# A change to a kernel

A Trainium2 kernel in Tile. Each change is traced through the code before it is run; then its result is given, and at the end why.

## The inputs

From the reference program:

~~~python
D_MODEL = 1024
BATCH = 1
SEQ = 512
DEPTH = 2
N_MIXERS = 2
EPS = 1e-6
A_EXPAND = 2
A_WIDTH = A_EXPAND * D_MODEL
A_CHUNK = 128
A_HEADS = 16
A_HEAD_DIM = A_WIDTH // A_HEADS
B_GROUPS = ((128, 1), (512, 4), (2048, 16))
B_N_GROUPS = len(B_GROUPS)
B_HEADS = 16
B_HEAD_DIM = 64
B_WIDTH = B_HEADS * B_HEAD_DIM
B_QKV = B_N_GROUPS * 3 * B_WIDTH
B_TOTAL_HEADS = B_N_GROUPS * B_HEADS
REL_BUCKETS = 32
REL_EXACT = 8
REL_MAX_DISTANCE = 1024
N_A_LAYERS = (DEPTH + 1) // 2
N_B_LAYERS = DEPTH // 2
NEG_INF = -1e30
N_MEM = 256
N_A_LAYERS_2 = DEPTH // 2
N_B_LAYERS_2 = DEPTH - N_A_LAYERS_2
QBLOCK = 128
TOK_HEADS = 12
HEAD_DIM = 64
MEM_HEADS = 4
MEM_HEAD_DIM = 64
TOK_WIDTH = TOK_HEADS * HEAD_DIM
MEM_WIDTH = MEM_HEADS * MEM_HEAD_DIM
MIX_WIDTH = TOK_WIDTH + MEM_WIDTH
MLA_Q_RANK = 256
MLA_KV_RANK = 128
MLA_NOPE = 64
MLA_ROPE = 32
MLA_V = HEAD_DIM
ROPE_THETA = 10000.0
MLA_IN = MLA_Q_RANK + MLA_KV_RANK + MLA_ROPE + MEM_WIDTH
NSA_GROUPS = 2
NSA_BRANCHES = 3
def setup_inputs(seed=0):
    out = dict(first_inputs(seed))
    for name, value in second_inputs(seed + 1).items():
        if name != "x":
            out[name + "_2"] = value
    return out
def setup_inputs(seed=0):
    import zlib
    import numpy as np
    out = dict(_drawn_inputs(seed))
    spreads = {}
    factors = {'mla_q_norm_g_2': 8.0,
     'mla_kv_norm_g_2': 8.0,
     'cmp_pos_2': 5.051,
     'cmp_b1_2': 28.338,
     'mem_2': 2.824,
     'w_mem_kv_2': 2.788}
    for name, (base, spread) in spreads.items():
        noise = np.random.default_rng([zlib.crc32(name.encode()), seed]).standard_normal(out[name].shape)
        drawn = base * np.exp(spread * noise) if base else spread * noise
        out[name] = __import__('jax').numpy.asarray(drawn.astype(out[name].dtype))
    for name, factor in factors.items():
        out[name] = (out[name] * factor).astype(out[name].dtype)
    return out
~~~

## The kernel

This version passes the check below. Parts that the changes do not touch are left out, as marked.

~~~python
import math
from contextlib import ExitStack
import numpy as np
import concourse.bass as bass
import concourse.tile as tile
from concourse import mybir
from concourse._compat import with_exitstack
from concourse.masks import make_identity
F32 = mybir.dt.float32
F32R = mybir.dt.float32r
I32 = mybir.dt.int32
AF = mybir.ActivationFunctionType
ALU = mybir.AluOpType
AX = mybir.AxisListType
NEG = -1e30
ALPHA = 4.0 ** 0.25
VL = 896
FF = 2816
NFC = FF // 128
@with_exitstack
def tile_model(ctx: ExitStack, tc: tile.TileContext, a: dict, out: bass.AP, upto: int = 99):
    nc = tc.nc
    cp = ctx.enter_context(tc.tile_pool(name="cp", bufs=1))
    wp = ctx.enter_context(tc.tile_pool(name="wp", bufs=4))
    sp = ctx.enter_context(tc.tile_pool(name="sp", bufs=1))
    pp = ctx.enter_context(tc.tile_pool(name="pp", bufs=2, space=bass.MemoryType.PSUM))
    dp = ctx.enter_context(tc.tile_pool(name="dp", bufs=1, space=bass.MemoryType.DRAM))
    seq = [0]
    pend = []
    def flush():
        while pend:
            pend.pop(0)()
    def nm(s):
        seq[0] += 1
        return f"{s}_{seq[0]}"
    def slab(shape, dt=F32, n="s4"):
        return sp.tile(list(shape), dt, tag="s4", bufs=26, name=nm(n))
    def pslab(shape, dt=F32, n="p4"):
        return sp.tile(list(shape), dt, tag="p4", bufs=11, name=nm(n))
    def t2(shape=(128, 512), dt=F32, n="t2"):
        return sp.tile(list(shape), dt, tag="t2", bufs=8, name=nm(n))
    def sm(shape=(128, 16), dt=F32, n="sm"):
        return sp.tile(list(shape), dt, tag="sm", bufs=16, name=nm(n))
    def ps(tag):
        return pp.tile([128, 512], F32, tag=tag, name=nm(tag))
    def f(t):
        return t.bitcast(F32)
    mm = nc.tensor.matmul
    act = nc.scalar.activation
    tt = nc.vector.tensor_tensor
    ts = nc.vector.tensor_scalar
    stt = nc.vector.scalar_tensor_tensor
    ident = cp.tile([128, 128], F32, name="ident")
    make_identity(nc, ident)
    flip = [0]
    def evac(dst, src, scale=None):
        flip[0] ^= 1
        if flip[0]:
            act(dst, src, AF.Copy, scale=1.0 if scale is None else scale)
        elif scale is None:
            nc.vector.tensor_copy(dst, src)
        else:
            ts(dst, src, scale, None, ALU.mult)
    def split(dst_hi, dst_lo, src):
        act(dst_hi, src, AF.Copy)
        tt(dst_lo, src, f(dst_hi), ALU.subtract)
    def wblk(src, n=1024, late=False):
        raw = wp.tile([128, 1024], F32, tag="wr", bufs=2, name=nm("wr"))[:, :n]
        if late:
            hi, lo = (pslab([128, 1024], F32R, "wt")[:, :n] for _ in range(2))
        else:
            hi, lo = (wp.tile([128, 1024], F32R, tag=g, name=nm(g))[:, :n] for g in ("wh", "wl"))
        nc.sync.dma_start(raw, src)
        act(hi, raw, AF.Copy)
        tt(lo, raw, f(hi), ALU.subtract)
        return hi, lo
    def rsqrt(v, n):
        t = sm((128, n), n="rt")
        r = sm((128, n), n="rr")
        y = sm((128, n), n="ry")
        ts(t.bitcast(I32), v.bitcast(I32), 1, None, ALU.logical_shift_right)
        ts(r.bitcast(I32), t.bitcast(I32), -1, 0x5F3759DF, ALU.mult, ALU.add)
        ts(y, v, -0.5, None, ALU.mult)
        for _ in range(3):
            if n == 1:
                stt(t, r, r, y, ALU.mult, ALU.mult)
            else:
                tt(t, r, r, ALU.mult)
                tt(t, t, y, ALU.mult)
            stt(r, t, 1.5, r, ALU.add, ALU.mult)
        return r
    def bcast(src, n=1024, pool=None):
        t = (pool or slab)([128, 1024], n="bc")[:, :n]
        nc.gpsimd.dma_start(t, src.partition_broadcast(128))
        return t
    class XT:
        def __init__(self, nk, ncol=512):
            per = 1024 // ncol
            self.per, self.ncol, self.nk = per, ncol, nk
            self.h = [slab([128, per, ncol], F32R, "xh") for _ in range(nk // per)]
            self.l = [slab([128, per, ncol], F32R, "xl") for _ in range(nk // per)]
        def __call__(self, k):
            j, r = divmod(k, self.per)
            return self.h[j][:, r, :], self.l[j][:, r, :]
        def fill(self, t, src):
            per = self.per
            for j in range(self.nk // 4):
                p = ps("pc" if j % 2 == 0 else "pd")
                for c in range(4):
                    nc.tensor.transpose(p[:, 128 * c : 128 * c + 128], src[:, 128 * (4 * j + c) : 128 * (4 * j + c) + 128], ident)
                pv = p.rearrange("p (c q) -> p c q", c=4)
                for c in range(0, 4, per):
                    i = (4 * j + c) // per
                    split(self.h[i][:, :, 128 * t : 128 * t + 128], self.l[i][:, :, 128 * t : 128 * t + 128], pv[:, c : c + per])
    class YT:
        def __init__(self, nk, np4=0, claim=False):
            self.np4 = np4
            self.s = {}
            if claim:
                for k in range(nk):
                    self.slot(k)
                    nc.gpsimd.tensor_copy(self.s[k][0:1, 0, 0:2], ident[0:1, 0:2])
        def slot(self, k):
            if k not in self.s:
                self.s[k] = (pslab if k < self.np4 else slab)([128, 2, 512], F32R, "yt")
            s = self.s[k]
            return s[:, 0, :], s[:, 1, :]
        def __call__(self, k):
            return self.slot(k)
    def passes(A, B):
        return ((A[0], B[0]), (A[0], B[1]), (A[1], B[0]))
    def tproj(p, w, xT, nk=8, c0=0, c1=512, wcol=128, m=128):
        n, last = 0, 3 * nk - 1
        for k in range(nk):
            wk = tuple(v[:, k * wcol : k * wcol + m] for v in w)
            xk = tuple(v[:, c0:c1] for v in xT(k))
            for l, r in passes(wk, xk):
                mm(p[:m, c0:c1], l, r, start=n == 0, stop=n == last)
                n += 1
    def nproj(yT, nk, wsrc, consume, tail=4):
        nb = nk // 2
        tail = min(tail, nb)
        for half in range(2):
            tags = ("pc", "pc", "pd", "pd") if half == 0 else ("pa", "pa", "pb", "pb")
            acc = [ps(tags[t]) for t in range(4)]
            def step(w, b, t):
                for kk in range(2):
                    k = 2 * b + kk
                    yk = tuple(v[:, 128 * t : 128 * t + 128] for v in yT(k))
                    wk = tuple(v[:, 512 * kk : 512 * kk + 512] for v in w)
                    for i, (l, r) in enumerate(passes(yk, wk)):
                        mm(acc[t], l, r, start=k == 0 and i == 0, stop=k == nk - 1 and i == 2)
            nt = tail if half == 1 else 0
            for b in range(nb - nt):
                w = wblk(wsrc[half, b])
                for t in range(4):
                    step(w, b, t)
            if nt:
                ws = [wblk(wsrc[half, b], late=True) for b in range(nb - nt, nb)]
            for t in range(4):
                if nt:
                    for i, b in enumerate(range(nb - nt, nb)):
                        step(ws[i], b, t)
                flush()
                consume(half, t, acc[t])
    X = [None] * 4
    def new_x():
        for t in range(4):
            X[t] = slab([128, 1024], n="x")
    new_x()
    def dump():
        for t in range(4):
            nc.sync.dma_start(out[0, 128 * t : 128 * t + 128, :], X[t])
    def sumsq(src, n):
        s = sm((128, 1), n="ss")
        j = t2((128, n), n="junk")
        act(j, src, AF.Square, accum_out=s)
        return s
    def pre_norm(t, g, hT):
        s = sm((128, 2), n="ss2")
        for h in range(2):
            j = t2(n="junk")
            act(j, X[t][:, 512 * h : 512 * h + 512], AF.Square, accum_out=s[:, h : h + 1])
        v = sm((128, 1), n="v")
        tt(v, s[:, 0:1], s[:, 1:2], ALU.add)
        ts(v, v, 1.0 / 1024, 1e-6, ALU.mult, ALU.add)
        r = rsqrt(v, 1)
        h_ = pslab([128, 1024], n="h")
        stt(h_, X[t], r, g, ALU.mult, ALU.mult)
        pend.append(lambda: hT.fill(t, h_))
    rb = cp.tile([32, 48], F32, name="rb")
    nc.gpsimd.dma_start(rb, a["rel_bias"])
    vrep = dp.tile([16, 128, VL], F32, name="vrep")
    def make_bias():
# ... lines 195 to 200 left out
            p = ps("pd")
            mm(p[:16, :n], rb[:, 16 * g : 16 * g + 16], oh[:, o : o + n], start=True, stop=True)
            tt(vec[:, o : o + n], p[:16, :n], msk[:, o : o + n], ALU.add)
        vd = dp.tile([16, VL], F32, name="vd")
# ... lines 205 to 209 left out
    def mem_load():
        ms = [pslab([128, 1024], n="mem") for _ in range(2)]
        for t in range(2):
            nc.sync.dma_start(ms[t], a["mem"][128 * t : 128 * t + 128, :])
        return ms
    def mem_T(ms):
        mT = XT(8, 256)
        for t in range(2):
            mT.fill(t, ms[t])
        return mT
    def mem_kv(L, mT):
        kd = dp.tile([128, 2, 256], F32, name=f"memk{L}")
        vd = dp.tile([128, 2, 256], F32, name=f"memv{L}")
# ... lines 223 to 225 left out
            p = ps("pa")
# ... lines 227 to 232 left out
            p = ps("pb")
# ... lines 234 to 243 left out
    def post_rms(acc, ss, t, g, nxt):
        v = sm((128, 1), n="v")
        tt(v, ss[:, 0:1], ss[:, 1:2], ALU.add)
        ts(v, v, 1.0 / 1024, 1e-6, ALU.mult, ALU.add)
        r = rsqrt(v, 1)
        for h in range(2):
            u = t2(n="u")
            stt(u, acc[h], r, g[:, 512 * h : 512 * h + 512], ALU.mult, ALU.mult)
            nc.gpsimd.tensor_tensor(X[t][:, 512 * h : 512 * h + 512], X[t][:, 512 * h : 512 * h + 512], u, ALU.add)
        if nxt:
            nxt(t)
    def rms_consumer(g, nxt):
        st = {}
        def consume(half, t, p):
            if half == 0:
                st[t] = (sm((128, 2), n="pss"), [None, None])
            j = t2(n="junk")
            act(j, p, AF.Square, accum_out=st[t][0][:, half : half + 1])
            st[t][1][half] = p
            if half == 1:
                post_rms(st[t][1], st[t][0], t, g, nxt)
        return consume
    def gmlp(hT, nxt):
# ... lines 267 to 271 left out
        stats = sp.tile([128, 4, 8, 6], F32, tag="st", bufs=1, name="gst")
# ... lines 273 to 275 left out
                p = ps("pa" if t % 2 else "pb")
# ... lines 277 to 295 left out
        def vnorm(j):
            for t in range(4):
                o = vg[j][:, t, :]
                c = 256 * (j % 4)
                stt(o, o, mvs[t][:, 0:1], gb[2 * (j // 4)][:, c : c + 256], ALU.subtract, ALU.mult)
                stt(o, o, rs[t], gb[2 * (j // 4) + 1][:, c : c + 256], ALU.mult, ALU.add)
        yT = YT(16, 7)
        for d in range(16):
            pu, pg = ps("pa"), ps("pb")
# ... lines 305 to 317 left out
            pq = ps("pc")
# ... lines 319 to 328 left out
    def dilated(hT, nxt):
# ... lines 330 to 336 left out
        yT = YT(8)
        for q4 in range(4):
            V = [pslab([128, 4, 256], n="V") for _ in range(3)]
# ... lines 340 to 342 left out
                    p = ps("pa" if b % 2 else "pb")
# ... lines 344 to 356 left out
            for hp in (2 * q4, 2 * q4 + 1):
# ... lines 358 to 360 left out
                    p = ps("pa")
# ... lines 362 to 371 left out
                po = ps("pb")
                for e in range(2):
                    hd = 2 * hp + e
                    R = slice(64 * e, 64 * e + 64)
# ... lines 376 to 383 left out
                    P = [Ph[t // 2][:, t % 2] for t in range(4)]
# ... lines 385 to 392 left out
                        sc = ps("pc")
# ... lines 394 to 411 left out
                    PT = []
                    for blk in range(4):
                        p = ps("pd")
# ... lines 415 to 432 left out
    def ln_consumer(L, i, scale, nxt):
        g = bcast(a["ln_g"][L, i])
        b = bcast(a["ln_b"][L, i])
        st = {}
        def consume(half, t, p):
            if half == 0:
                st[t] = sm((128, 12), n="lst")
            xs = X[t][:, 512 * half : 512 * half + 512]
            if scale is None:
                tt(xs, p, xs, ALU.add)
            else:
                stt(xs, p, scale, xs, ALU.mult, ALU.add)
            nc.vector.bn_stats(st[t][:, 6 * half : 6 * half + 6], xs)
            if half == 1:
                mv = sm((128, 2), n="mv")
                nc.vector.bn_aggr(mv, st[t].rearrange("p (a b) -> p a b", a=2))
                v = sm((128, 1), n="v")
                ts(v, mv[:, 1:2], 1e-5, None, ALU.add)
                r = rsqrt(v, 1)
                stt(X[t][:, :512], X[t][:, :512], mv[:, 0:1], g[:, :512], ALU.subtract, ALU.mult)
                stt(X[t][:, :512], X[t][:, :512], r, b[:, :512], ALU.mult, ALU.add)
                stt(X[t][:, 512:], X[t][:, 512:], mv[:, 0:1], g[:, 512:], ALU.subtract, ALU.mult)
                stt(X[t][:, 512:], X[t][:, 512:], r, b[:, 512:], ALU.mult, ALU.add)
                nxt(t)
        return consume
    def scale_x():
        for t in range(4):
            nc.gpsimd.tensor_scalar(X[t], X[t], ALPHA, None, ALU.mult)
    def next_T():
        box = []
        def nxt(t):
            if not box:
                box.append(XT(8))
            pend.append(lambda: box[0].fill(t, X[t]))
        return box, nxt
    def ffn(L, i, xT, nxt):
        yT = YT(NFC, 11)
        w0 = 2
        def fin(j, pg, pu):
            s = t2(n="sl")
            act(s, pg, AF.Silu)
            tt(s, s, pu, ALU.mult)
            split(*yT.slot(j), s)
        wsrc = a["ffn_gu"][L, i]
        pr = [(ps("pa"), ps("pb")) for _ in range(w0)]
# ... lines 478 to 486 left out
        for j in range(w0, NFC):
            pg, pu = ps("pa"), ps("pb")
            tproj(pg, wblk(wsrc[2 * j]), xT)
            tproj(pu, wblk(wsrc[2 * j + 1]), xT)
            fin(j, pg, pu)
        nproj(yT, NFC, a["ffn_down"][L, i], ln_consumer(L, 0 if i == 0 else 2, 0.5, nxt))
    class Causal:
        def __init__(self, b=None):
            self.a = pslab([128, 896], n="Pa")
            self.b = t2((128, 384), n="Pb") if b is None else b
        def __getitem__(self, t):
            return (self.b[:, 0:128], self.b[:, 128:384], self.a[:, 0:384], self.a[:, 384:896])[t]
    def causal_pt(P):
        PT = []
        for js in ((0,), (1,), (2, 3)):
            p = ps("pd")
            o = 0
            cols = {}
            for j in js:
                cols[j] = (o, 512 - 128 * j)
                for t in range(j, 4):
                    nc.tensor.transpose(p[:, o : o + 128], P[t][:, 128 * j : 128 * j + 128], ident)
                    o += 128
            s = t2(n="pt")
            evac(s[:, :o], p[:, :o])
            for j in js:
                PT.append(s[:, cols[j][0] : cols[j][0] + cols[j][1]])
        return PT
    def mem_attn(L, qm, yT, k0):
        kd, vd = memkv[L]
        mk = t2((128, 2, 256), n="mk")
        mv = t2((128, 2, 256), n="mv")
        nc.gpsimd.dma_start(mk, kd)
        nc.gpsimd.dma_start(mv, vd)
        for c in range(2):
            po = ps("pb")
            for e in range(2):
                R = slice(64 * e, 64 * e + 64)
                P = pslab([128, 4, 256], n="Pm")
                nmx = sm((128, 4), n="nmx")
                den = sm((128, 4), n="den")
                for tp in range(2):
                    sc = ps("pc")
                    for i in range(2):
                        t = 2 * tp + i
                        mm(sc[:, 256 * i : 256 * i + 256], qm[R, c, 128 * t : 128 * t + 128], mk[R, c, :], start=True, stop=True)
                    nc.vector.tensor_reduce(nmx[:, 2 * tp : 2 * tp + 2], sc.rearrange("p (t k) -> p t k", t=2), AX.X, ALU.max, negate=True)
                    for i in range(2):
                        t = 2 * tp + i
                        act(P[:, t], sc[:, 256 * i : 256 * i + 256], AF.Exp, bias=nmx[:, t : t + 1], accum_out=den[:, t : t + 1])
                nc.vector.reciprocal(den, den)
                for t in range(4):
                    ts(P[:, t], P[:, t], den[:, t : t + 1], None, ALU.mult)
                for j in range(2):
                    p = ps("pd")
                    for t in range(4):
                        nc.tensor.transpose(p[:, 128 * t : 128 * t + 128], P[:, t, 128 * j : 128 * j + 128], ident)
                    s = t2(n="pt")
                    evac(s, p)
                    mm(po[R, :], mv[:, j, 128 * c + 64 * e : 128 * c + 64 * e + 64], s, start=j == 0, stop=j == 1)
            split(*yT.slot(k0 + c), po)
    def causal_scores(P, fill, bias, scale):
        mx = sm((128, 4), n="mx")
        den = sm((128, 4), n="den")
        for t in range(4):
            nk = 128 * t + 128
            sc = ps("pc" if t % 2 else "pa")
            fill(sc, t, nk)
            nc.vector.tensor_tensor_reduce(P[t], sc[:, :nk], bias[:, 512 - nk :], 1.0, -3e38, ALU.add, ALU.max, mx[:, t : t + 1])
        ts(mx, mx, -scale, None, ALU.mult)
        for t in range(4):
            act(P[t], P[t], AF.Exp, bias=mx[:, t : t + 1], scale=scale, accum_out=den[:, t : t + 1])
        ts(den, den, 1e-30, None, ALU.max)
        nc.vector.reciprocal(den, den)
        return den
    def mla(xT, nxt):
        SC = 96.0 ** -0.5
        mrq = slab([128, 2, 512], n="mrq")
        mask, rq = mrq[:, 0], mrq[:, 1]
        nc.gpsimd.dma_start(mask, a["c_causal"])
        nc.gpsimd.dma_start(rq, a["c_ropeq"])
        rk = sp.tile([128, 4, 2, 32], F32, tag="st", bufs=1, name="rk")
        nc.gpsimd.dma_start(rk, a["c_ropek"])
        gq = sm((128, 3), n="gq")
        nc.gpsimd.dma_start(gq, a["mla_g"])
        acc = [ps("pa" if t < 2 else "pb") for t in range(4)]
        ws = [wblk(a["mla_in"][b], 896) for b in range(4)]
        for t in range(4):
            if t == 3:
                flush()
            n = 0
            for b in range(4):
                for kk in range(2):
                    xk = tuple(v[:, 128 * t : 128 * t + 128] for v in xT(2 * b + kk))
                    wk = tuple(v[:, 448 * kk : 448 * kk + 448] for v in ws[b])
                    for l, r in passes(xk, wk):
                        mm(acc[t][:, :448], l, r, start=n == 0, stop=n == 23)
                        n += 1
        scale_x()
        qm = slab([128, 2, 512], n="qm")
        cT = YT(3)
        kr = slab([128, 512], n="kr")
        for t in range(4):
            s = sm((128, 2), n="css")
            j = t2(n="junk")
            act(j[:, :256], acc[t][:, :256], AF.Square, accum_out=s[:, 0:1])
            act(j[:, 256:384], acc[t][:, 256:384], AF.Square, accum_out=s[:, 1:2])
            v = sm((128, 2), n="cv")
            ts(v[:, 0:1], s[:, 0:1], 1.0 / 256, 1e-6, ALU.mult, ALU.add)
            ts(v[:, 1:2], s[:, 1:2], 1.0 / 128, 1e-6, ALU.mult, ALU.add)
            r = rsqrt(v, 2)
            cn = t2(n="cn")
            ts(cn[:, :256], acc[t][:, :256], r[:, 0:1], None, ALU.mult)
            ts(cn[:, 256:384], acc[t][:, 256:384], r[:, 1:2], None, ALU.mult)
            tmp = sp.tile([128, 2, 32], F32, tag="pcmp", bufs=2, name=nm("ktmp"))
            tt(tmp, acc[t][:, 384:448].rearrange("p (a b) -> p a b", a=2), rk[:, t], ALU.mult)
            k4 = cn[:, 384:512].rearrange("p (c d) -> p c d", c=4)
            tt(k4, tmp[:, 0:1, :].to_broadcast([128, 4, 32]), tmp[:, 1:2, :].to_broadcast([128, 4, 32]), ALU.add)
            p = ps("pd")
            for c in range(4):
                nc.tensor.transpose(p[:, 128 * c : 128 * c + 128], cn[:, 128 * c : 128 * c + 128], ident)
            cs = slice(128 * t, 128 * t + 128)
            for c in range(3):
                pc = p[:, 128 * c : 128 * c + 128]
                h_, l_ = cT.slot(c)
                act(h_[:, cs], pc, AF.Copy, scale=gq[:, c : c + 1])
                stt(l_[:, cs], pc, gq[:, c : c + 1], f(h_[:, cs]), ALU.mult, ALU.subtract)
            nc.vector.tensor_copy(kr[:, cs], p[:, 384:512])
        for c in range(2):
            p = ps("pa")
            tproj(p, wblk(a["mla_qm"][c]), xT)
            evac(qm[:, c, :], p, 0.125)
        vh = [pslab([128, 4, 256], n="vh") for _ in range(3)]
        wv_ = wblk(a["mla_uv"], 768)
        for t in range(4):
            for h in range(3):
                p = ps("pb")
                ck = tuple(v[:, 128 * t : 128 * t + 128] for v in cT(2))
                for i, (l, r) in enumerate(passes(ck, tuple(v[:, 256 * h : 256 * h + 256] for v in wv_))):
                    mm(p[:, :256], l, r, start=i == 0, stop=i == 2)
                evac(vh[h][:, t, :], p[:, :256])
        qh, kh = {}, {}
        def heads(grp):
            wk_ = wblk(a["mla_uk"][grp], 256)
            wq_ = wblk(a["mla_uq"][grp])
            for c in (2 * grp, 2 * grp + 1):
                kh[c] = slab([128, 2, 512], n="kh")
                qh[c] = slab([128, 2, 512], n="qh")
                p = ps("pa")
                for i, (l, r) in enumerate(passes(tuple(v[:, 128 * (c % 2) : 128 * (c % 2) + 128] for v in wk_), cT(2))):
                    mm(p, l, r, start=i == 0, stop=i == 2)
                for e in range(2):
                    R = slice(64 * e, 64 * e + 64)
                    Q = slice(64 - 64 * e, 128 - 64 * e)
                    evac(kh[c][R, e], p[R])
                    nc.gpsimd.tensor_copy(kh[c][Q, e], kr[Q])
                for e in range(2):
                    p = ps("pa")
                    n = 0
                    for k in range(2):
                        o = 512 * (c % 2) + 256 * e + 128 * k
                        for l, r in passes(tuple(v[:, o : o + 128] for v in wq_), cT(k)):
                            mm(p, l, r, start=n == 0, stop=n == 5)
                            n += 1
                    R = slice(64 * e, 64 * e + 64)
                    Q = slice(64 - 64 * e, 128 - 64 * e)
                    act(qh[c][R, e], p[R], AF.Copy)
                    tt(qh[c][Q, e], p[Q], rq[Q], ALU.mult)
        yT = YT(8, 0, True)
        def attend(c):
            po = ps("pb")
            for e in range(2):
                h = 2 * c + e
                R = slice(64 * e, 64 * e + 64)
                P = Causal()
                def fill(sc, t, nk):
                    mm(sc[:, :nk], qh[c][:, e, 128 * t : 128 * t + 128], kh[c][:, e, :nk], start=True, stop=True)
                den = causal_scores(P, fill, mask, SC)
                for t in range(4):
                    ts(P[t], P[t], den[:, t : t + 1], None, ALU.mult)
                PT = causal_pt(P)
                for j in range(4):
                    mm(po[R, 128 * j :], vh[h // 4][:, j, 64 * (h % 4) : 64 * (h % 4) + 64], PT[j], start=j == 0, stop=j == 3)
            split(*yT.slot(c), po)
        heads(0)
        mem_attn(0, qm, yT, 6)
        heads(1)
        attend(0)
        attend(1)
        heads(2)
        for c in range(2, 6):
            attend(c)
        order = [6, 7, 0, 1, 2, 3, 4, 5]
        nproj(lambda k: yT(order[k]), 8, a["w_out"][0], ln_consumer(0, 1, None, nxt))
    shared = {}
    def nsa_kv(xT):
        kd = dp.tile([2, 128, 512], F32, name="nsa_k")
        vd = dp.tile([128, 2, 4, 128], F32, name="nsa_v")
        kcd = dp.tile([128, 64], F32, name="nsa_kc")
        vcd = dp.tile([32, 2, 64], F32, name="nsa_vc")
        pos = sp.tile([128, 2, 16], F32, tag="st", bufs=1, name="cpos")
        nc.gpsimd.dma_start(pos, a["cmp_pos"])
        zz_ = []
        w0 = [wblk(a["nsa_k"][c]) for c in range(4)]
        pk = [ps("pa"), ps("pa"), ps("pb"), ps("pb")]
        for half in range(2):
            for c in range(4):
                tproj(pk[c], w0[c], xT, c0=256 * half, c1=256 * half + 256)
            flush()
        for j in range(2):
            p = pk[j]
            zz = [pslab([128, 1024], n="z"), slab([128, 1024], n="zl")]
            z = zz[0].rearrange("p (g t) -> p g t", g=2)
            for g in range(2):
                s = p[64 * g : 64 * g + 64]
                evac(z[0:64, g, :], s)
                evac(z[64:128, g, 0:511], s[:, 1:512])
            zl = zz[1][:, :992].rearrange("p (a g n) -> p a g n", a=16, g=2)
            for g in range(2):
                zs = z[:, g, :]
                for hh in range(2):
                    src = bass.AP(zs.tensor, zs.offset + 16 * hh, [list(zs.ap[0]), [2, 8], [16, 31]])
                    pz = pos[:, j, 8 * hh : 8 * hh + 8].unsqueeze(2).to_broadcast([128, 8, 31])
                    tt(zl[:, 8 * hh : 8 * hh + 8, g, :], src, pz, ALU.add)
            zh, zo = (pslab([128, 16, 62], F32R, n="zr") for _ in range(2))
            zf = zl.rearrange("p a g n -> p a (g n)")
            act(zh, zf, AF.Copy)
            tt(zo, zf, f(zh), ALU.subtract)
            zz_.append((zh, zo))
        for i in range(2):
            s = t2(n="nk")
            evac(s, pk[2 + i])
            nc.gpsimd.dma_start(kd[i], s)
# ... lines 720 to 722 left out
            p = ps("pb")
# ... lines 724 to 732 left out
        for j in range(2):
            zh, zo = zz_[j]
            pcm = ps("pb")
# ... lines 736 to 748 left out
            pt = ps("pc")
# ... lines 750 to 755 left out
            po = ps("pd")
            if j == 0:
                for c in range(2):
                    mm(po[:, :62], w2[:, c].rearrange("p a d -> p (a d)"), ht[:, c, :], start=c == 0, stop=c == 1)
                s = t2((128, 62), n="kc")
                nc.vector.tensor_copy(s, po[:, :62])
                nc.gpsimd.dma_start(kcd[:, :62], s)
            else:
                for g in range(2):
                    for c in range(2):
                        mm(po[:31, 64 * g : 64 * g + 64], ht[:, c, 31 * g : 31 * g + 31], w2[:, c, 0], start=c == 0, stop=c == 1)
                s = t2((31, 2, 64), n="vc")
                nc.vector.tensor_copy(s, po[:31, :128].rearrange("p (g d) -> p g d", g=2))
                nc.gpsimd.dma_start(vcd[0:31], s)
        shared.update(kd=kd, vd=vd, kcd=kcd, vcd=vcd)
    def nsa(xT, nxt):
        kh = [slab([128, 2, 512], F32R, n="kh") for _ in range(2)]
        kl = [slab([128, 2, 512], F32R, n="kl") for _ in range(2)]
        for i in range(2):
            kf = pslab([128, 2, 512], n="kf")
            for g in range(2):
                for e in range(2):
                    nc.gpsimd.dma_start(kf[64 * e : 64 * e + 64, g, :], shared["kd"][i, 64 * g : 64 * g + 64, :])
            act(kh[i], kf, AF.Copy)
            tt(kl[i], kf, f(kh[i]), ALU.subtract)
        vv = slab([128, 2, 4, 128], n="nv")
        nc.gpsimd.dma_start(vv, shared["vd"])
        kvc = slab([128, 64 + 128], n="kvc")
        kc, vc = kvc[:, :62], kvc[:31, 64:].rearrange("p (g d) -> p g d", g=2)
        nc.gpsimd.dma_start(kc, shared["kcd"][:, :62])
        nc.gpsimd.dma_start(vc, shared["vcd"][0:31])
        rm = sm((128, 1), n="rm")
        nc.gpsimd.dma_start(rm, a["c_row"])
        G = sp.tile([128, 4, 36], F32, tag="st", bufs=1, name="gates")
        qa = [slab([128, 2, 512], n="nq") for _ in range(4)]
        order = (6, 7, 0, 1, 2, 3, 4, 5)
        w0 = [wblk(a["nsa_q"][c]) for c in order[:4]]
        pq = [ps("pa"), ps("pa"), ps("pb"), ps("pb")]
        for half in range(2):
            for i in range(4):
                tproj(pq[i], w0[i], xT, c0=256 * half, c1=256 * half + 256)
            flush()
        scale_x()
        for i, c in enumerate(order):
            if i >= 4:
                p = ps("pa")
                tproj(p, wblk(a["nsa_q"][c]), xT)
            else:
                p = pq[i]
            evac(qa[c // 2][:, c % 2, :], p, 0.125)
        p = ps("pb")
        tproj(p, wblk(a["nsa_gate"], 288), xT, wcol=36, m=36)
        gt = t2((36, 512), n="gt")
        act(gt, p[:36], AF.Tanh, scale=0.5)
        ts(gt, gt, 0.5, 0.5, ALU.mult, ALU.add)
        p = ps("pb")
        for t in range(4):
            nc.tensor.transpose(p[:, 36 * t : 36 * t + 36], gt[:, 128 * t : 128 * t + 128], ident[:36, :36])
        nc.vector.tensor_copy(G, p[:, :144].rearrange("p (t c) -> p t c", t=4))
        G4 = G.rearrange("p t (h b) -> p t h b", b=3)
        ts(G4[:, 0, :, 0], G4[:, 0, :, 0], rm, None, ALU.mult)
        yT = YT(8, 0, True)
        pcs = [slab([128, 2, 3, 4, 32], n="Pc") for _ in range(2)]
        for g in range(2):
            for e in range(2):
                cb = t2((128, 3, 4, 31), n="cb")
                nc.gpsimd.dma_start(cb, a["c_alibic"][:, 6 * g + e : 6 * g + e + 5 : 2])
                R = slice(64 * e, 64 * e + 64)
                sc = ps("pa")
                for j in range(3):
                    c = 3 * g + j
                    for t in range(4):
                        o = 128 * j + 32 * t
                        mm(sc[:, o : o + 31], qa[c // 2][R, c % 2, 128 * t : 128 * t + 128], kc[R, 31 * g : 31 * g + 31], start=True, stop=True)
                P3 = pcs[g][:, e].rearrange("p h t n -> p (h t) n")[:, :, :31]
                mx = sm((128, 12), n="mx")
                dc = sm((128, 12), n="dc")
                tt(P3, sc[:, :384].rearrange("p (h n) -> p h n", n=32)[:, :, :31], cb.rearrange("p h t n -> p (h t) n"), ALU.add)
                nc.vector.tensor_reduce(mx, P3, AX.X, ALU.max)
                tt(P3, P3, mx.unsqueeze(2).to_broadcast([128, 12, 31]), ALU.subtract)
                act(P3, P3, AF.Exp)
                nc.vector.tensor_reduce(dc, P3, AX.X, ALU.add)
                ts(dc, dc, 1e-30, None, ALU.max)
                nc.vector.reciprocal(dc, dc)
                d3 = dc.rearrange("p (h t) -> p h t", t=4)
                tt(d3, d3, G4[:, :, 6 * g + e : 6 * g + e + 5 : 2, 0].rearrange("p t h -> p h t"), ALU.mult)
                tt(P3, P3, dc.unsqueeze(2).to_broadcast([128, 12, 31]), ALU.mult)
        mem_attn(1, qa[3], yT, 6)
        for c in range(6):
            qs = slab([128, 2, 512], F32R, n="qs")
            ab = slab([128, 2, 512], n="ab")
            nc.gpsimd.dma_start(ab, a["c_alibi"][:, 2 * c : 2 * c + 2, :])
            for e in range(2):
                R = slice(64 * e, 64 * e + 64)
                Q = slice(64 - 64 * e, 128 - 64 * e)
                act(qs[R, e], qa[c // 2][R, c % 2], AF.Copy)
                tt(qs[Q, e], qa[c // 2][R, c % 2], f(qs[R, e]), ALU.subtract)
            po = ps("pb")
            for e in range(2):
                h = 2 * c + e
                g = h // 6
                R = slice(64 * e, 64 * e + 64)
                Ps = []
                Pb = pslab([128, 768], n="Pb")
                for br in range(2):
                    P = Causal(Pb[:, 384 * br : 384 * br + 384])
                    Ps.append(P)
                    def fill(sc, t, nk):
                        qt = qs[:, e, 128 * t : 128 * t + 128]
                        mm(sc[:, :nk], qt, kh[br][:, g, :nk], start=True, stop=False)
                        mm(sc[:, :nk], qt, kl[br][:, g, :nk], start=False, stop=True)
                    den = causal_scores(P, fill, ab[:, e], 1.0)
                    tt(den, den, G4[:, :, h, br + 1], ALU.mult)
                    for t in range(4):
                        ts(P[t], P[t], den[:, t : t + 1], None, ALU.mult)
                p = ps("pd")
                for t in range(4):
                    nc.tensor.transpose(p[:31, 128 * t : 128 * t + 128], pcs[g][:, e, c % 3, t, :31], ident)
                pct = t2(n="pct")
                evac(pct[:31], p[:31])
                mm(po[R, :], vc[:, g, :], pct[:31], start=True, stop=False)
                for br in range(2):
                    PT = causal_pt(Ps[br])
                    for j in range(4):
                        mm(po[R, 128 * j :], vv[:, br, j, 64 * g : 64 * g + 64], PT[j], start=False, stop=br == 1 and j == 3)
            split(*yT.slot(c), po)
        ok = [6, 7, 0, 1, 2, 3, 4, 5]
        nproj(lambda k: yT(ok[k]), 8, a["w_out"][1], ln_consumer(1, 1, None, nxt))
    def stop(n):
        if upto == n:
            dump()
            return True
        return False
    ms = mem_load()
    for t in range(4):
# ... lines 891 to 899 left out
    def nxt_b(t):
        if upto == 1:
            return
        if not box:
            box.append(XT(8))
            box.append(bcast(a["norm_pre"][1]))
        pre_norm(t, box[1], box[0])
    gmlp(hT, nxt_b)
# ... lines 908 to 911 left out
    xb, nx = next_T()
    dilated(box[0], nx if upto > 2 else (lambda t: None))
    if stop(2):
        return
    def emit(t):
        nc.sync.dma_start(out[0, 128 * t : 128 * t + 128, :], X[t])
# ... lines 918 to 941 left out
def _tpack(w):
    k, n = w.shape
    return w.reshape(k // 128, 128, n // 128, 128).transpose(2, 1, 0, 3).reshape(n // 128, 128, k)
def _npack(w):
    k, n = w.shape
    return w.reshape(k // 256, 2, 128, n // 512, 512).transpose(3, 0, 2, 1, 4).reshape(n // 512, k // 256, 128, 1024)
def _vpack(w):
    k, n = w.shape
    return w.reshape(2, 4, 128, n // 256, 256).transpose(3, 0, 2, 1, 4).reshape(n // 256, 2, 128, 1024)
def _bucket(rel):
    n = np.abs(rel)
    nf = np.maximum(n, 1).astype(np.float32)
    large = 8 + (np.log(nf / np.float32(8)) / np.float32(math.log(128.0)) * np.float32(8)).astype(np.int32)
    large = np.minimum(large, 15)
    return np.where(rel > 0, 16, 0) + np.where(n < 8, n, large)
# ... lines 957 to 960 left out
    mk = np.zeros((16, VL), f32)
# ... lines 962 to 994 left out
def _layout(i):
    A = {k: np.asarray(v) for k, v in i.items()}
# ... lines 997 to 1051 left out
def kernel(**inputs):
# ... lines 1053 to 1057 left out
    for name, v in _layout(inputs).items():
        arrays[f"in_{name}_dram"] = v
        aps[name] = nc.dram_tensor(f"in_{name}_dram", v.shape, mybir.dt.from_np(v.dtype), kind="ExternalInput").ap()
    out = nc.dram_tensor("out_0_dram", (1, 512, 1024), F32, kind="ExternalOutput").ap()
# ... lines 1062 to 1066 left out
~~~

## The check

Each version is built for the chip and then run in the instruction-level simulator with its race detector on. The run must end, and the outputs must be finite and agree with the reference within bounds. A version can fail by a data race, a semaphore race, a deadlock, NaN or inf, wrong values, a read of memory that it has not written, or a refusal by the build. The simulator fills memory that was never written with NaN and refuses most reads of bytes that still belong to an earlier tile. Tile gives a tile its slot at its first write; tiles of one tag take their slots in the order in which the code first writes them, while other ready work may be reordered; a deadlock over slots is found when the kernel is built. The race detector takes semaphore waits and drains, with what follows from them, as order. Queue order serves between TensorE's matmuls and transposes, except in the row-tile case below; on another engine it does not order a compute instruction's write after an earlier compute instruction's read, whatever the distance. It also counts as data races, when nothing orders them, two engines on one PSUM bank and 32-partition quadrant, reads included; two matmuls from different row tiles of one tiling mode into one bank and quadrant; and two Pool instructions in which different Q7 cores both read or both write the same 16 partitions, the cores being counted from each operand's start partition. A wait on an engine's compute instruction covers its earlier compute instructions. Most reads of SBUF or PSUM bytes last written under another tensor's name are refused, padding included.

## Change 1, to the kernel above

~~~diff
--- before.py
+++ after.py
@@ -518,33 +518,61 @@
         mv = t2((128, 2, 256), n="mv")
         nc.gpsimd.dma_start(mk, kd)
         nc.gpsimd.dma_start(mv, vd)
-        for c in range(2):
-            po = ps("pb")
-            for e in range(2):
-                R = slice(64 * e, 64 * e + 64)
-                P = pslab([128, 4, 256], n="Pm")
-                nmx = sm((128, 4), n="nmx")
-                den = sm((128, 4), n="den")
-                for tp in range(2):
-                    sc = ps("pc")
-                    for i in range(2):
-                        t = 2 * tp + i
-                        mm(sc[:, 256 * i : 256 * i + 256], qm[R, c, 128 * t : 128 * t + 128], mk[R, c, :], start=True, stop=True)
-                    nc.vector.tensor_reduce(nmx[:, 2 * tp : 2 * tp + 2], sc.rearrange("p (t k) -> p t k", t=2), AX.X, ALU.max, negate=True)
-                    for i in range(2):
-                        t = 2 * tp + i
-                        act(P[:, t], sc[:, 256 * i : 256 * i + 256], AF.Exp, bias=nmx[:, t : t + 1], accum_out=den[:, t : t + 1])
-                nc.vector.reciprocal(den, den)
+        po = {}
+        def head(c, e):
+            R = slice(64 * e, 64 * e + 64)
+            P = pslab([128, 4, 256], n="Pm")
+            nmx = sm((128, 4), n="nmx")
+            den = sm((128, 4), n="den")
+            for tp in range(2):
+                sc = ps("pc")
+                for i in range(2):
+                    t = 2 * tp + i
+                    mm(sc[:, 256 * i : 256 * i + 256], qm[R, c, 128 * t : 128 * t + 128], mk[R, c, :], start=True, stop=True)
+                nc.vector.tensor_reduce(nmx[:, 2 * tp : 2 * tp + 2], sc.rearrange("p (t k) -> p t k", t=2), AX.X, ALU.max, negate=True)
+                for i in range(2):
+                    t = 2 * tp + i
+                    act(P[:, t], sc[:, 256 * i : 256 * i + 256], AF.Exp, bias=nmx[:, t : t + 1], accum_out=den[:, t : t + 1])
+            yield
+            nc.vector.reciprocal(den, den)
+            for t in range(4):
+                ts(P[:, t], P[:, t], den[:, t : t + 1], None, ALU.mult)
+            yield
+            if e == 0:
+                po[c] = ps("pb")
+            PT = []
+            for j in range(2):
+                p = ps("pd")
                 for t in range(4):
-                    ts(P[:, t], P[:, t], den[:, t : t + 1], None, ALU.mult)
-                for j in range(2):
-                    p = ps("pd")
-                    for t in range(4):
-                        nc.tensor.transpose(p[:, 128 * t : 128 * t + 128], P[:, t, 128 * j : 128 * j + 128], ident)
-                    s = t2(n="pt")
-                    evac(s, p)
-                    mm(po[R, :], mv[:, j, 128 * c + 64 * e : 128 * c + 64 * e + 64], s, start=j == 0, stop=j == 1)
-            split(*yT.slot(k0 + c), po)
+                    nc.tensor.transpose(p[:, 128 * t : 128 * t + 128], P[:, t, 128 * j : 128 * j + 128], ident)
+                s = t2(n="pt")
+                evac(s, p)
+                PT.append(s)
+            for j in range(2):
+                mm(po[c][R, :], mv[:, j, 128 * c + 64 * e : 128 * c + 64 * e + 64], PT[j], start=j == 0, stop=j == 1)
+            if e == 1:
+                split(*yT.slot(k0 + c), po[c])
+            yield
+        return pipeline([head(c, e) for c in range(2) for e in range(2)])
+    def pipeline(heads):
+        prev = None
+        for h in heads:
+            next(h)
+            yield
+            if prev is not None:
+                next(prev)
+                yield
+            next(h)
+            prev = h
+        yield
+        next(prev)
+    def run(gen, fillers=()):
+        fillers = list(fillers)
+        for _ in gen:
+            if fillers:
+                fillers.pop(0)()
+        for x in fillers:
+            x()
     def causal_scores(P, fill, bias, scale):
         mx = sm((128, 4), n="mx")
         den = sm((128, 4), n="den")
@@ -556,9 +584,14 @@
         ts(mx, mx, -scale, None, ALU.mult)
         for t in range(4):
             act(P[t], P[t], AF.Exp, bias=mx[:, t : t + 1], scale=scale, accum_out=den[:, t : t + 1])
+        return den
+    def causal_norm(P, den, gate=None):
         ts(den, den, 1e-30, None, ALU.max)
         nc.vector.reciprocal(den, den)
-        return den
+        if gate is not None:
+            tt(den, den, gate, ALU.mult)
+        for t in range(4):
+            ts(P[t], P[t], den[:, t : t + 1], None, ALU.mult)
     def mla(xT, nxt):
         SC = 96.0 ** -0.5
         mrq = slab([128, 2, 512], n="mrq")
@@ -625,57 +658,59 @@
                 for i, (l, r) in enumerate(passes(ck, tuple(v[:, 256 * h : 256 * h + 256] for v in wv_))):
                     mm(p[:, :256], l, r, start=i == 0, stop=i == 2)
                 evac(vh[h][:, t, :], p[:, :256])
-        qh, kh = {}, {}
-        def heads(grp):
-            wk_ = wblk(a["mla_uk"][grp], 256)
-            wq_ = wblk(a["mla_uq"][grp])
-            for c in (2 * grp, 2 * grp + 1):
-                kh[c] = slab([128, 2, 512], n="kh")
-                qh[c] = slab([128, 2, 512], n="qh")
-                p = ps("pa")
-                for i, (l, r) in enumerate(passes(tuple(v[:, 128 * (c % 2) : 128 * (c % 2) + 128] for v in wk_), cT(2))):
-                    mm(p, l, r, start=i == 0, stop=i == 2)
+        qh, kh, wg = {}, {}, {}
+        def keys(c):
+            if c % 2 == 0:
+                wg[c // 2] = (wblk(a["mla_uk"][c // 2], 256), wblk(a["mla_uq"][c // 2]))
+            kh[c] = slab([128, 2, 512], n="kh")
+            qh[c] = slab([128, 2, 512], n="qh")
+            p = ps("pa")
+            for i, (l, r) in enumerate(passes(tuple(v[:, 128 * (c % 2) : 128 * (c % 2) + 128] for v in wg[c // 2][0]), cT(2))):
+                mm(p, l, r, start=i == 0, stop=i == 2)
+            for e in range(2):
+                R = slice(64 * e, 64 * e + 64)
+                Q = slice(64 - 64 * e, 128 - 64 * e)
+                evac(kh[c][R, e], p[R])
+                nc.gpsimd.tensor_copy(kh[c][Q, e], kr[Q])
+        def queries(c, e):
+            p = ps("pa")
+            n = 0
+            for k in range(2):
+                o = 512 * (c % 2) + 256 * e + 128 * k
+                for l, r in passes(tuple(v[:, o : o + 128] for v in wg[c // 2][1]), cT(k)):
+                    mm(p, l, r, start=n == 0, stop=n == 5)
+                    n += 1
+            R = slice(64 * e, 64 * e + 64)
+            Q = slice(64 - 64 * e, 128 - 64 * e)
+            act(qh[c][R, e], p[R], AF.Copy)
+            tt(qh[c][Q, e], p[Q], rq[Q], ALU.mult)
+        def parts(*cs):
+            for c in cs:
+                yield lambda c=c: keys(c)
                 for e in range(2):
-                    R = slice(64 * e, 64 * e + 64)
-                    Q = slice(64 - 64 * e, 128 - 64 * e)
-                    evac(kh[c][R, e], p[R])
-                    nc.gpsimd.tensor_copy(kh[c][Q, e], kr[Q])
-                for e in range(2):
-                    p = ps("pa")
-                    n = 0
-                    for k in range(2):
-                        o = 512 * (c % 2) + 256 * e + 128 * k
-                        for l, r in passes(tuple(v[:, o : o + 128] for v in wq_), cT(k)):
-                            mm(p, l, r, start=n == 0, stop=n == 5)
-                            n += 1
-                    R = slice(64 * e, 64 * e + 64)
-                    Q = slice(64 - 64 * e, 128 - 64 * e)
-                    act(qh[c][R, e], p[R], AF.Copy)
-                    tt(qh[c][Q, e], p[Q], rq[Q], ALU.mult)
+                    yield lambda c=c, e=e: queries(c, e)
         yT = YT(8, 0, True)
-        def attend(c):
-            po = ps("pb")
-            for e in range(2):
-                h = 2 * c + e
-                R = slice(64 * e, 64 * e + 64)
-                P = Causal()
-                def fill(sc, t, nk):
-                    mm(sc[:, :nk], qh[c][:, e, 128 * t : 128 * t + 128], kh[c][:, e, :nk], start=True, stop=True)
-                den = causal_scores(P, fill, mask, SC)
-                for t in range(4):
-                    ts(P[t], P[t], den[:, t : t + 1], None, ALU.mult)
-                PT = causal_pt(P)
-                for j in range(4):
-                    mm(po[R, 128 * j :], vh[h // 4][:, j, 64 * (h % 4) : 64 * (h % 4) + 64], PT[j], start=j == 0, stop=j == 3)
-            split(*yT.slot(c), po)
-        heads(0)
-        mem_attn(0, qm, yT, 6)
-        heads(1)
-        attend(0)
-        attend(1)
-        heads(2)
-        for c in range(2, 6):
-            attend(c)
+        po = {}
+        def head(c, e):
+            R = slice(64 * e, 64 * e + 64)
+            P = Causal()
+            def fill(sc, t, nk):
+                mm(sc[:, :nk], qh[c][:, e, 128 * t : 128 * t + 128], kh[c][:, e, :nk], start=True, stop=True)
+            den = causal_scores(P, fill, mask, SC)
+            yield
+            causal_norm(P, den)
+            yield
+            if e == 0:
+                po[c] = ps("pb")
+            h = 2 * c + e
+            PT = causal_pt(P)
+            for j in range(4):
+                mm(po[c][R, 128 * j :], vh[h // 4][:, j, 64 * (h % 4) : 64 * (h % 4) + 64], PT[j], start=j == 0, stop=j == 3)
+            if e == 1:
+                split(*yT.slot(c), po[c])
+            yield
+        run(mem_attn(0, qm, yT, 6), parts(0, 1))
+        run(pipeline([head(c, e) for c in range(6) for e in range(2)]), parts(2, 3, 4, 5))
         order = [6, 7, 0, 1, 2, 3, 4, 5]
         nproj(lambda k: yT(order[k]), 8, a["w_out"][0], ln_consumer(0, 1, None, nxt))
     shared = {}
@@ -796,10 +831,14 @@
                 tproj(pq[i], w0[i], xT, c0=256 * half, c1=256 * half + 256)
             flush()
         scale_x()
+        yT = YT(8, 0, True)
+        mem = mem_attn(1, qa[3], yT, 6)
         for i, c in enumerate(order):
             if i >= 4:
                 p = ps("pa")
                 tproj(p, wblk(a["nsa_q"][c]), xT)
+                for _ in range(2):
+                    next(mem)
             else:
                 p = pq[i]
             evac(qa[c // 2][:, c % 2, :], p, 0.125)
@@ -814,7 +853,7 @@
         nc.vector.tensor_copy(G, p[:, :144].rearrange("p (t c) -> p t c", t=4))
         G4 = G.rearrange("p t (h b) -> p t h b", b=3)
         ts(G4[:, 0, :, 0], G4[:, 0, :, 0], rm, None, ALU.mult)
-        yT = YT(8, 0, True)
+        run(mem)
         pcs = [slab([128, 2, 3, 4, 32], n="Pc") for _ in range(2)]
         for g in range(2):
             for e in range(2):
@@ -840,45 +879,48 @@
                 d3 = dc.rearrange("p (h t) -> p h t", t=4)
                 tt(d3, d3, G4[:, :, 6 * g + e : 6 * g + e + 5 : 2, 0].rearrange("p t h -> p h t"), ALU.mult)
                 tt(P3, P3, dc.unsqueeze(2).to_broadcast([128, 12, 31]), ALU.mult)
-        mem_attn(1, qa[3], yT, 6)
-        for c in range(6):
-            qs = slab([128, 2, 512], F32R, n="qs")
-            ab = slab([128, 2, 512], n="ab")
-            nc.gpsimd.dma_start(ab, a["c_alibi"][:, 2 * c : 2 * c + 2, :])
-            for e in range(2):
-                R = slice(64 * e, 64 * e + 64)
-                Q = slice(64 - 64 * e, 128 - 64 * e)
-                act(qs[R, e], qa[c // 2][R, c % 2], AF.Copy)
-                tt(qs[Q, e], qa[c // 2][R, c % 2], f(qs[R, e]), ALU.subtract)
-            po = ps("pb")
-            for e in range(2):
-                h = 2 * c + e
-                g = h // 6
-                R = slice(64 * e, 64 * e + 64)
-                Ps = []
-                Pb = pslab([128, 768], n="Pb")
-                for br in range(2):
-                    P = Causal(Pb[:, 384 * br : 384 * br + 384])
-                    Ps.append(P)
-                    def fill(sc, t, nk):
-                        qt = qs[:, e, 128 * t : 128 * t + 128]
-                        mm(sc[:, :nk], qt, kh[br][:, g, :nk], start=True, stop=False)
-                        mm(sc[:, :nk], qt, kl[br][:, g, :nk], start=False, stop=True)
-                    den = causal_scores(P, fill, ab[:, e], 1.0)
-                    tt(den, den, G4[:, :, h, br + 1], ALU.mult)
-                    for t in range(4):
-                        ts(P[t], P[t], den[:, t : t + 1], None, ALU.mult)
-                p = ps("pd")
-                for t in range(4):
-                    nc.tensor.transpose(p[:31, 128 * t : 128 * t + 128], pcs[g][:, e, c % 3, t, :31], ident)
-                pct = t2(n="pct")
-                evac(pct[:31], p[:31])
-                mm(po[R, :], vc[:, g, :], pct[:31], start=True, stop=False)
-                for br in range(2):
-                    PT = causal_pt(Ps[br])
-                    for j in range(4):
-                        mm(po[R, 128 * j :], vv[:, br, j, 64 * g : 64 * g + 64], PT[j], start=False, stop=br == 1 and j == 3)
-            split(*yT.slot(c), po)
+        po, qs, ab = {}, {}, {}
+        def head(c, e):
+            if e == 0:
+                qs[c] = slab([128, 2, 512], F32R, n="qs")
+                ab[c] = slab([128, 2, 512], n="ab")
+                nc.gpsimd.dma_start(ab[c], a["c_alibi"][:, 2 * c : 2 * c + 2, :])
+            h = 2 * c + e
+            g = h // 6
+            R = slice(64 * e, 64 * e + 64)
+            Q = slice(64 - 64 * e, 128 - 64 * e)
+            act(qs[c][R, e], qa[c // 2][R, c % 2], AF.Copy)
+            tt(qs[c][Q, e], qa[c // 2][R, c % 2], f(qs[c][R, e]), ALU.subtract)
+            Ps, dens = [], []
+            Pb = pslab([128, 768], n="Pb")
+            for br in range(2):
+                P = Causal(Pb[:, 384 * br : 384 * br + 384])
+                Ps.append(P)
+                def fill(sc, t, nk):
+                    qt = qs[c][:, e, 128 * t : 128 * t + 128]
+                    mm(sc[:, :nk], qt, kh[br][:, g, :nk], start=True, stop=False)
+                    mm(sc[:, :nk], qt, kl[br][:, g, :nk], start=False, stop=True)
+                dens.append(causal_scores(P, fill, ab[c][:, e], 1.0))
+            yield
+            for br in range(2):
+                causal_norm(Ps[br], dens[br], G4[:, :, h, br + 1])
+            yield
+            if e == 0:
+                po[c] = ps("pb")
+            p = ps("pd")
+            for t in range(4):
+                nc.tensor.transpose(p[:31, 128 * t : 128 * t + 128], pcs[g][:, e, c % 3, t, :31], ident)
+            pct = t2(n="pct")
+            evac(pct[:31], p[:31])
+            mm(po[c][R, :], vc[:, g, :], pct[:31], start=True, stop=False)
+            for br in range(2):
+                PT = causal_pt(Ps[br])
+                for j in range(4):
+                    mm(po[c][R, 128 * j :], vv[:, br, j, 64 * g : 64 * g + 64], PT[j], start=False, stop=br == 1 and j == 3)
+            if e == 1:
+                split(*yT.slot(c), po[c])
+            yield
+        run(pipeline([head(c, e) for c in range(6) for e in range(2)]))
         ok = [6, 7, 0, 1, 2, 3, 4, 5]
         nproj(lambda k: yT(ok[k]), 8, a["w_out"][1], ln_consumer(1, 1, None, nxt))
     def stop(n):
~~~

### Trace

1. Hunks in order.
- `mem_attn`: becomes a function that loads `mk`, `mv` (tag t2) at once and returns a generator. Tags p4, sm, t2 and PSUM pc, pd, pb.
- `pipeline` and `run`: scheduling helpers.
- `causal_scores` is split; `causal_norm` takes reciprocal, gate and scaling.
- `mla`: `heads` becomes `keys`/`queries`, interleaved with the heads. Tags s4 (`kh`, `qh`), wh/wl, pa, pb.
- `nsa`: `yT = YT(8, 0, True)` and `mem_attn(1, ...)` move ahead of the `order` loop, two `next(mem)` go into trips i >= 4, and `run(mem)` follows the gates.
- `nsa` head loop: pipelined; `qs`, `ab`, `po` become dictionaries.

2. Helper protocol. For each head `pipeline` runs `next(h)` (scores), yields, runs `next(prev)` (third part), yields, then `next(h)` (normalise). Four heads give 1 + 2*3 + 1 = 8 yields, and the last `next(prev)` follows the eighth. Every head body has three yields, so no `StopIteration` escapes. In `nsa`, trips i = 4..7 call `next(mem)` eight times and `run(mem)` does head 3's last part. The counts agree.

3. Does the third part of a head see normalised P? Head 0: scores, normalise, head 1 scores, head 0 PV, head 1 normalise. Yes. `po[c]` is made at e == 0 and split at e == 1. The two heads write partitions 0–63 and 64–127, which are different quadrants, so the `start` of e = 1 does not clear the bits of e = 0; the Trainium skill's PSUM page bounds the clear to the bank and the quadrants written.

4. `mla` fillers. `mem_attn` has 8 yields for the six parts of c = 0, 1, so these are all issued before the causal pipeline. That has 1 + 2*11 + 1 = 24 yields for twelve parts: `keys(2)` at yield 1, its queries at 2 and 3, c = 3 at 4–6, c = 4 at 7–9, c = 5 at 10–12. Head index 4 (c = 2, e = 0) runs its scores just before yield 8, and index 6 just before yield 12. Keys and queries are written earlier in both cases. The dictionary lookups hold.

5. `mla` slots on s4 (26). X 4, `mrq` 1, `qm` 1, `cT` 3, `kr` 1, `yT` 8 make 18. xT is last read by `mla_qm`, in front of the claims. c = 0, 1 add 4 and c = 2, 3 add 4: 26, with `qm` free once mem attention ends. `keys(4)` at yield 7 needs two more, and c = 0's pair was last read by head index 1, before yield 2. It fits. `wh`/`wl`: at most two `wg` pairs, 4 slots. t2: two `Pb` and three `pt`, 5 of 8. p4: `vh` 3 plus two `Pa`. These close.

6. `nsa` slots on s4, question: does claiming `yT` early still fit? A slot is taken at first write, in code order within the tag. On entry the live tiles are:
- X: 4, read later by `ln_consumer`.
- xT: `XT(8)` at 512 columns has `per` = 2, so 4 `h` and 4 `l`, 8 in all. The call line is left out, but `tproj` with `nk=8` reads `xT(0)` to `xT(7)`, in hi and lo, and the printed `next_T` builds `XT(8)`.
- `kh` 2, `kl` 2, `vv` 1, `kvc` 1: first written at the top of `nsa`, read by the heads at the end.

That is 4 + 8 + 4 + 2 = 18. `qa` is created by then, but `slab(...)` takes no slot; its first write is `evac(qa[c // 2][:, c % 2, :], p, 0.125)` in the loop.

7. Now `yT = YT(8, 0, True)` stands before that loop. Its constructor runs `nc.gpsimd.tensor_copy(self.s[k][0:1, 0, 0:2], ident[0:1, 0:2])` for k = 0..7 with `np4=0`, so eight s4 tiles are first written before any `qa`. 18 + 8 = 26: every slot of tag s4 is taken.

8. Loop trip i = 0, c = 6: `evac` first-writes `qa[3]`, and needs a 27th slot. Which of the 26 can be released first? `kh`, `kl`, `vv`, `kvc` wait for the attention heads, which read `qa`. `yT` is read by the final `nproj`. X is live until after that. Only xT remains, and its last readers are the `tproj` calls of trips i = 4..7 and of the gate.

9. Can those `tproj` calls go ahead under reordering? Trip 4 does `p = ps("pa")`. Tag pa has `bufs=2`, held by `pq[0]` and `pq[1]`, each freed only by its `evac` at trips 0 and 1, both into `qa[3]`. So the cycle is: `qa[3]` waits for an xT slot; xT waits for the trip-4 projection; that waits for a pa bank; the bank waits for the evac into `qa[3]`. The gate's `ps("pb")` is similarly stuck, since `pq[2]` and `pq[3]` evacuate into `qa[0]`, after `qa[3]` in the tag.

10. Does another release or order break it? In the old code the eight `yT` claims came after the gate projection: 18 + 4 `qa` = 22 while xT was live, then 14 + 8 + 2 `pcs` + `qs` + `ab` = 26. So the old order fits exactly, which supports the live count. Were `qa` somehow placed first, 22 + 8 = 30 would leave `yT` slots 6 and 7 waiting for xT, with `po[0]` and `po[1]` holding both pb banks ahead of the gate's `ps("pb")`; that also closes a cycle. Reordering other ready work does not help, since no ready work frees an s4 slot.

11. Remaining places. The pipelined heads of `nsa` hold 6 p4 tiles (`Pb` and two `Pa` each, two heads) of 11. `qs[c]` and `ab[c]` are last read in the scores, so the next pair can reuse their slots. `act(qs[c][R, e], ...)` and the `tt` into `Q` write both halves of slice e before the scores read it. No further fault.

12. Weighing: helpers, values and `mla` slots hold. The moved claim in `nsa` fills tag s4 exactly and makes the release of xT depend on tiles that need its slots. This is fixed by code order and holds on every schedule, and a slot deadlock is found when the kernel is built. Forecast: a deadlock. Some doubt rests on the left-out call line of `nsa`.

Verdict before the run: it deadlocks (chance of passing: 4 in 100).

### Result

The version deadlocked.

~~~text
DeadlockException: Deadlock detected!
Tile nq_2881_19154 (needed by I-19417, InstActivation from kernel.py::59) is waiting for a slot of tag 's4' of pool 'sp' (bufs=26); all of that tag's slots are held by kh_2869_19125, kh_2870_19126, kl_2871_19127, kl_2872_19128, kvc_2876_19145, nv_2875_19143, x_1_74, x_2_75, x_3_76, x_4_77, xh_2840_18925, xh_2841_18926, xh_2842_18927, xh_2843_18928, xl_2844_18929, xl_2845_18930, xl_2846_18931, xl_2847_18932, yt_2900_19397, yt_2901_19399, yt_2902_19401, yt_2903_19403, yt_2904_19405, yt_2905_19407, yt_2906_19409, yt_2907_19411.
Tile pa_2910_19421 (needed by I-19428, InstMatmult from kernel.py::138) is waiting for a slot of tag 'pa' of pool 'pp' (bufs=2); all of that tag's slots are held by pa_2894_19179, pa_2895_19180.
Tile wh_2962_19683 (needed by I-19686, InstActivation from kernel.py::74) is waiting for a slot of tag 'wh' of pool 'wp' (bufs=4); all of that tag's slots are held by wh_2912_19423, wh_2926_19490, wh_2940_19559, wh_2953_19629.
Tile wr_3363_21348 (needed by I-21351, InstDMACopy from kernel.py::73) is waiting for a slot of tag 'wr' of pool 'wp' (bufs=2); all of that tag's slots are held by wr_2961_19682, wr_3360_21318.
If the tiles on a line above must be live at the same time, raise bufs= for their tag or give some of them another tag.
  line 1104, in kernel: with _tile.TileContext(nc) as tc:
~~~

## Trying a fix

Steps 6 to 9 found it: `x_1`–`x_4`, eight `xh`/`xl`, `kh`, `kl`, `nv`, `kvc` and `yt_2900`–`yt_2907` fill tag s4's 26, so `nq_2881` waits; `pa_2910` is the same cycle. The `wh`/`wr` lines follow. Only `mla` claims similarly, after xT's last reader. Dropping `nsa`'s early claim suffices.

~~~diff
--- before.py
+++ after.py
@@ -832,5 +832,5 @@
             flush()
         scale_x()
-        yT = YT(8, 0, True)
+        yT = YT(8)
         mem = mem_attn(1, qa[3], yT, 6)
         for i, c in enumerate(order):
~~~

While xT lives, s4 holds 18, four `qa` and at most two `yt`: 24. Later, the fullest point is c = 5: 18 without xT, six `yt`, `qs`, `ab` and their successors give 26 even before a release. On pb, `po[1]` stays open across the gate, whose two tiles must share the other bank; the first ends at its Tanh, so this should fit. The main doubt is a fault in the pipelined `nsa` heads that the build never reached. Chance of passing: 87 in 100.

The patched version passed the check.

The pass confirms that the early claim was the fault and that six tiles fit behind the two early splits; it proves nothing on a chip, where the patched version was not run. It cures the fault, giving up only the claims in `nsa`. The forecast's "18 without xT, six `yt`" counts slots 6 and 7 twice: 18 already holds them, and four more plus `qs`, `ab` and their successors make 26. No other printed claim needs mending.

## Why change 1 failed

Deciding rule, from the check's terms: a slot is taken at first write, in code order within a tag, so a claim counts from its `tensor_copy` and not from its first real use. Together with every tile whose release waits on a later first write of that tag, it must leave a slot for that write; here the claims fitted, in exactly 26, and left none for `qa[3]`. Before the change the claim stood after the gate projection, xT's last reader in `nsa`, so `qa` came first and the eight claims could wait for xT's slots.

On a chip. The build stops while the instructions are being ordered, so no program exists and nothing reaches a chip.

The trace in hindsight. Steps 7 to 9 decided it, and they hold. Step 6 rested on the left-out call of `nsa` for xT's size; the four `xh` and four `xl` among the holders settle it. The hypothetical order in step 10, with all of `qa` placed before eight claims, was not run. No second fault was named, and the pass of the patched version agrees with the closures of steps 2 to 5 and 11.

To carry over. When a change moves a claiming first write earlier, recount that tag's live tiles at the new place, and check whether the tile whose release is needed has its last reader behind the blocked write, directly or through another tag, such as a PSUM bank that only that write can free.
